# A change to a kernel

A Trainium2 kernel in raw Bass. Each change is traced through the code before it is run; then its result is given, and at the end why.

## The inputs

From the reference program:

~~~python
D_MODEL = 1024
BATCH = 1
SEQ = 256
DEPTH = 2
CHUNK = 64
RET_HEADS = 4
RET_DK = 128
RET_DV = 256
CA_HEADS = 8
CA_DH = 64
CA_LEFT_CHUNKS = 8
REL_CLIP = 256
DA_HEADS = 4
DA_DH = 64
Q_BLOCK = 128
FFN_HIDDEN = -(-8 * D_MODEL // (3 * 256)) * 256
ROPE_THETA = 10000.0
LN_EPS = 1e-5
NEG_INF = -1e30
DEEPNORM_ALPHA = (2.0 * DEPTH) ** 0.25
DEEPNORM_BETA = (8.0 * DEPTH) ** -0.25
N_BRANCHES = 3
RET_QK_W = RET_HEADS * RET_DK
RET_V_W = RET_HEADS * RET_DV
CA_W = CA_HEADS * CA_DH
DA_QK_W = 2 * DA_HEADS * DA_DH
DA_V_W = DA_HEADS * 2 * DA_DH
IN_WIDTHS = (RET_QK_W, RET_QK_W, RET_V_W, RET_V_W, CA_W, CA_W, CA_W, DA_QK_W, DA_QK_W, DA_V_W, N_BRANCHES * D_MODEL)
IN_IS_VALUE = (False, False, True, False, False, False, True, False, False, True, False)
IN_TOTAL = sum(IN_WIDTHS)
D_CONV = 256
CONV_GROUPS = 4
CONV_WIDTH = 3
D_GMLP = 256
GMLP_HEADS = 4
GMLP_HEAD_DIM = D_GMLP // GMLP_HEADS
GMLP_CHUNK = 128
HEAD_DIM = 64
NSA_HEADS = 8
NSA_KV_HEADS = 2
def setup_inputs(seed=0):
    out = dict(first_inputs(seed))
    for name, value in second_inputs(seed + 1).items():
        if name != "x":
            out[name + "_2"] = value
    return out
def setup_inputs(seed=0):
    import zlib
    import numpy as np
    out = dict(_drawn_inputs(seed))
    spreads = {}
    factors = {'ret_norm_g': 8.0,
     'ca_rel_bias': 8.0,
     'da_lambda_q1': 3.632,
     'da_norm_g': 8.0,
     'b_merge': 3.212,
     'ck_b1_2': 3.155}
    for name, (base, spread) in spreads.items():
        noise = np.random.default_rng([zlib.crc32(name.encode()), seed]).standard_normal(out[name].shape)
        drawn = base * np.exp(spread * noise) if base else spread * noise
        out[name] = __import__('jax').numpy.asarray(drawn.astype(out[name].dtype))
    for name, factor in factors.items():
        out[name] = (out[name] * factor).astype(out[name].dtype)
    return out
~~~

## The kernel

This version passes the check below. Parts that the changes do not touch are left out, as marked.

~~~python
from contextlib import ExitStack
import math
import numpy as np
import concourse.bass as bass
from concourse import mybir
from concourse.alu_op_type import AluOpType as ALU
F = mybir.dt.float32
R = mybir.dt.float32r
BF = mybir.dt.bfloat16
ACT = mybir.ActivationFunctionType
AX = mybir.AxisListType.X
DEPTH = 2
D = 1024
S = 256
FF = 2816
ALPHA = (2.0 * DEPTH) ** 0.25
EPS = 1e-5
NEG = -1e30
GC = 0.044715
GS = math.sqrt(2.0 / math.pi)
UNIT = 2048
SHARE1 = 0.4
SHARE2 = 0.95
PART = 1.44
NRAW = 3
NHL = 3
CO = {}
_at = 0
for _n, _w in (("ident", 128), ("cosR", 128), ("sinR", 256), ("cosD", 64), ("sinD", 128), ("decay", 1024),
               ("chunk", 128), ("causal", 128), ("tril", 128), ("am", 30), ("mm", 30), ("own", 2), ("head", 4)):
    CO[_n] = (_at, _at + _w)
    _at += _w
NCONST = _at
def constants():
    c = np.zeros((128, NCONST), np.float32)
    p = np.arange(128)
    def put(name, a):
        c[:, CO[name][0]:CO[name][1]] = a.reshape(128, -1)
    put("ident", np.eye(128))
    for name, d in (("R", 128), ("D", 64)):
        inv = (np.float32(10000.0) ** (-np.arange(0, d, 2, dtype=np.float32) / np.float32(d))).astype(np.float32)
        ang = (np.arange(S, dtype=np.float32)[:, None] * inv[None, :]).astype(np.float32)
        cos = np.cos(ang).astype(np.float32).reshape(2, 128, d // 2).transpose(1, 0, 2)
        sin = np.sin(ang).astype(np.float32).reshape(2, 128, d // 2).transpose(1, 0, 2)
        put("cos" + name, cos)
        put("sin" + name, np.stack([-sin, sin], axis=2))
    lg = np.log1p(-np.exp2(-5.0 - np.arange(4)))
    n = np.arange(S)
    cn, cm = n[None, :] // 64, p[:, None] // 64
    diff = n[None, :] - p[:, None]
    dec = np.zeros((128, 4, S))
    for h in range(4):
        dec[:, h] = np.where(cn >= cm, np.exp(lg[h] * np.where(cn == cm, np.abs(diff), diff)), 0.0)
    put("decay", dec * 128 ** -0.5)
    put("chunk", np.where((p[:, None] >= 64) & (p[None, :] < 64), NEG, 0.0))
    put("causal", np.where(p[:, None] > p[None, :], NEG, 0.0))
    put("tril", np.where(p[None, :] <= p[:, None], 1.0, 0.0))
    t = p[:, None, None] + 128 * np.arange(2)[None, :, None]
    ok = 16 * np.arange(15)[None, None, :] + 31 <= t
    put("am", np.where(ok, 0.0, NEG))
    put("mm", np.where(ok, 1.0, 0.0))
    put("own", np.where(p[:, None] // 60 == np.arange(2)[None, :], 0.5, 0.0))
    put("head", np.where((p[:, None] // 15) % 4 == np.arange(4)[None, :], 1.0, 0.0))
    return c
class Events(dict):
    counting = True
    def __missing__(self, event):
        if event is None or self.counting:
            return None, 0
        raise KeyError(event)
class Signal:
    def __init__(self, sem, step, at):
        self.sem, self.step, self.at, self.count = sem, step, at, 0
    def up(self, *events):
        self.count += self.step
        for x in events:
            self.at[x] = self.sem, self.count
        return self.sem
    @property
    def now(self):
        return self.sem, self.count
class Counted:
    def then_inc(self, sem, n):
        return self
def counted(*a, **k):
    return Counted()
class Engine:
    def __init__(self, e):
        self.e, self.seen = e, {}
        if e is None:
            self.matmul = self.transpose = self.activation = self.tensor_tensor = self.tensor_scalar = counted
            self.scalar_tensor_tensor = self.tensor_reduce = self.tensor_copy = self.bn_stats = self.bn_aggr = counted
            self.reciprocal = self.memset = self.dma_start = counted
    def wait_ge(self, sem, value):
        if self.e is not None and value > self.seen.get(sem, 0):
            self.seen[sem] = value
            self.e.wait_ge(sem, value)
class TensorE(Engine):
    def __init__(self, e):
        super().__init__(e)
        if e is not None:
            self.matmul, self.transpose = e.matmul, e.transpose
class ScalarE(Engine):
    def __init__(self, e):
        super().__init__(e)
# ... lines 106 to 127 left out
        self.full, self.free = ("full", ring.name, n), ("free", ring.name, n)
        self.before = before
# ... lines 130 to 133 left out
    def take(self):
        slot = self.order.pop(0)
        self.n += 1
        u = Use(self, slot, self.n, self.latest[slot])
        self.latest[slot] = u.free
        return u
    def give(self, *uses):
        for u in uses:
            assert u.slot not in self.order
            self.order.append(u.slot)
# ... lines 144 to 160 left out
def mix(a, b, share, all_=True):
# ... lines 162 to 174 left out
    for _ in b if all_ else ():
# ... lines 176 to 204 left out
class Plan:
    def __init__(self, mem, I):
        self.m, self.I = mem, I
# ... lines 208 to 212 left out
        self.PB = Ring("PB", [m["psum"][:, i, :] for i in range(8)])
# ... lines 214 to 223 left out
    def add(self, kind, *args):
        self.steps.append((kind, args))
# ... lines 226 to 237 left out
    def C(self, name):
        return self.m["const"][:, CO[name][0]:CO[name][1]]
# ... lines 240 to 317 left out
def script(P):
    m, I = P.m, P.I
    XT, O1, O2, X = P.XT, P.O1, P.O2, m["x"]
    PB, TH, TM, RT, ER, ET = P.PB, P.TH, P.TM, P.RT, P.ER, P.ET
    C = P.C
    add = P.add
# ... lines 324 to 326 left out
    def turn_split(src, nk, dst, k0, src_events, before, i, out, scale=1.0, taken=()):
# ... lines 328 to 335 left out
    def n_parts(w, r, c0, src, src_events, banks, first, last, after=()):
# ... lines 337 to 346 left out
    def in_halves(pieces, more=lambda: None):
        turn, affine = P.half
        P.half = None
# ... lines 350 to 358 left out
        P.ahead = NHL
        P.tick()
        P.tick()
    def proj_n(w, c0, after=()):
# ... lines 363 to 373 left out
        yield from n_parts(w, 0, c0, XT, [xt_events(v, i) for i in range(2)], b, (True, True), False)
        yield PART
        yield from n_parts(w, 4, c0, XT, [xt_events(v, i) for i in range(2)], b, (False, False), True, after)
        P.res = b
    def t_parts(src, src_events, nk, view, segs, n, ncols, after=()):
# ... lines 379 to 390 left out
        P.res = banks
    def t_unit(*args):
        for _ in t_parts(*args):
            pass
        return P.res
    def t_proj(w, c0, nk=8, cols=256, src=None, src_events=None, after=()):
        segs, n = wk(w, 0, nk, c0, cols)
        if src is None:
            src, src_events = XT, xt_events(P.xv)
        return src, src_events, nk, by_col(nk), segs, n, cols // 128, after
    def proj_t(*args, **kw):
        return t_unit(*t_proj(*args, **kw))
    def first_units(two, more):
        P.ahead = 1
        v = P.xv
        us = [P.unit(segs, UNIT) for segs in two]
        bs = [PB.take() for _ in two]
        def pieces(n, i, parts):
            for p in [q for p in parts for q in (2 * p, 2 * p + 1)]:
                add("first_piece", us[n], bs[n], i, p, xt_i(v, i, p), p == 0 and i == 0, p == 3, i == 1 and p == 3)
        in_halves(pieces, more)
        return bs
    def layer_norm(acc, gb, gb_event, tail, final=False):
# ... lines 414 to 420 left out
        smalls = [(P.small(12), P.small(2), P.small(1), P.small(1)) for _ in range(2)]
# ... lines 422 to 426 left out
        def turn(i):
            banks[i] = [PB.take() for _ in range(2)]
            add("ln_turn", i, banks[i], new)
        def affine(i, between=lambda: None):
            tms = [TM.take() for _ in range(2)]
# ... lines 432 to 452 left out
        P.half = (lambda: turn(1), lambda: affine(1))
# ... lines 454 to 457 left out
    def out_part(w, acc, src_events, c, r=0, ks=(0, 2)):
        segs, n = wk(w, r * 128, 4, c * 512, 512)
        g = P.unit(segs, n, True)
        for n, k0 in enumerate(ks):
# ... lines 462 to 485 left out
    def ffn(f, gate_up, down, scale, before, setup=iter(())):
        v = P.xv
        def up(j, b=None, n=False):
            h = O2[:, :, j % 4, :]
            free = before if j < 4 else ("ht read", f, (j - 4) // 2)
            if b is None:
                b, = t_unit(XT, xt_events(v), 8, by_pair, gate_up(j), UNIT, 2, [("xt read", v, 0)] if j == 21 else [])
            th, tm = TH.take(), TM.take()
            add("ffn_gate", b, th, tm, n, 0.5 * scale / ALPHA)
            PB.give(b)
            TH.give(th)
            if n:
                def turn():
                    tb = PB.take()
                    add("ffn_turn", tb, tm, h, free, ("ht", f, j))
                    PB.give(tb)
                    TM.give(tm)
                P.later(1, turn)
                return
            add("ffn_split", tm, h, free, ("ht", f, j))
            TM.give(tm)
# ... lines 507 to 519 left out
        for j, b in enumerate(first_units([gate_up(0), gate_up(1)], begin)):
# ... lines 521 to 532 left out
        for _ in setup:
            pass
        us = [dn_unit(9)]
        P.ahead = 2
# ... lines 537 to 540 left out
        P.ahead = NHL
        return acc, [lambda d=d, c=c: dn(d, us[d - 9], 1, c) for d in (9, 10) for c in range(2)]
    def score_pair(q, k, js, i, bias, mask, rs, q_events):
        bs, ers = [PB.take() for _ in range(2)], [ER.take() for _ in range(2)]
        K = 128 * (i + 1)
        add("score_pair", bs, [[q[64 * hh:64 * hh + 64, j, i * 128:(i + 1) * 128] for hh in range(2)] for j in js],
            [[k(hh, j)[:, 0:K] for hh in range(2)] for j in js], mask, i, q_events)
        for hh in range(2):
            if bias is not None:
                add("biased", bs[hh], 2, K, bias(hh, js, K), ers[hh], P.small(2), rs[hh])
            else:
                add("soft", bs[hh], 2, K, P.small(2), ers[hh], rs[hh])
        PB.give(*bs)
# ... lines 554 to 567 left out
        K, T = 128 * (i + 1), i + 1
# ... lines 569 to 577 left out
    def weigh(er, er_event, heads, i, ob, first, v_of, odim, v_events, after=()):
        K, T = 128 * (i + 1), i + 1
# ... lines 580 to 582 left out
        P.flip = not P.flip
# ... lines 584 to 611 left out
    def copy_t(banks, dst, t0, scale, before, name):
        for k, b in enumerate(banks):
            add("copy", b, b.ap.rearrange("p (c t) -> p c t", c=2), dst[:, t0 + 2 * k:t0 + 2 * k + 2, :], scale, before, [name])
            PB.give(b)
    def staging(loads, n, o):
        add("stage_in", loads, n, o["tag"])
        def turn():
            b = PB.take()
            col = P.small(n)
            add("stage_turn", b, n, col, o["tag"])
            PB.give(b)
            return col
        return turn
    def first_setup(l, o):
# ... lines 626 to 634 left out
        turn = staging([(rows("b_merge"), 0, 24)] +
                       [(rows(n), 24 + 8 * k, 32 + 8 * k) for k, n in enumerate(("ln1_g", "ln1_b", "ln2_g", "ln2_b"))], 56, o)
# ... lines 637 to 655 left out
    def first(l, o, now, nxt):
# ... lines 657 to 688 left out
        def merge(br, w_br, src, nk, src_events):
            bmh = o["bmh"]
            order = (2, 3, 0, 1) if br == 2 else (0, 1, 2, 3)
            for n, u in enumerate(order):
# ... lines 693 to 704 left out
                elif u % 2 == 0:
                    yield from t_parts(*t_proj(w_br, u * 256, nk=4, cols=512, src=src, src_events=src_events, after=after))
# ... lines 707 to 719 left out
        def retention():
            def head(h):
                b, er = PB.take(), ER.take()
                dh = C("decay")[:, h * 256:(h + 1) * 256]
# ... lines 724 to 738 left out
            return weave([head(h) for h in range(4)], 2)
        def ca_attention():
# ... lines 741 to 745 left out
            def task(i, jp):
# ... lines 747 to 758 left out
                outs = [(hh, ob.ap[64 * hh:64 * hh + 64, j * 128:(j + 1) * 128], v1[:, mt, (2 * j + hh) * 64:(2 * j + hh + 1) * 64],
                         ets[hh].ap[:, (n * T + mt) * 128:(n * T + mt + 1) * 128]) for n, j in enumerate(js) for mt in range(T) for hh in range(2)]
# ... lines 761 to 810 left out
        at = Line()
        mix(chain(linear_b(), lambda: at.mark("B"), at.until("retention"), linear_c(), P.flush, lambda: at.mark("C"),
# ... lines 813 to 815 left out
            chain(retention, lambda: at.mark("retention"), at.until("B"), ca_attention,
                  lambda: at.mark("ca"), at.until("C"), da_attention, lambda: at.mark("da")), SHARE1)
        acc = [[PB.take(), PB.take()] for _ in range(2)]
        for _ in chain(residual(acc, 0), residual(acc, 1), *(out_part(I["w_out"][l], acc, [[("merge split", l, 1)]] * 2, c, 4) for c in range(2))):
            pass
        P.o1_read = ("o1 read", "first", l)
        layer_norm(acc, o["bm"][:, 24:40], ("cols",) + o["tag"], out_end(I["w_out"][l], acc, [[("merge split", l, 0)]] * 2, P.o1_read, 0))
# ... lines 823 to 829 left out
        layer_norm(acc, o["bm"][:, 40:56], ("cols",) + o["tag"], tail)
    def swiglu(l, which, before, setup=iter(())):
        def gate_up(j):
            return [(lambda a, g=g: a.rearrange("p (k g c) -> p k g c", k=8, g=2)[:, :, g, :],
                     I[f"ffn{which}_{n}_2"][l][:, j * 128:(j + 1) * 128].rearrange("(k p) f -> p k f", p=128))
                    for g, n in enumerate(("gate", "up"))]
        f = ("second", l, which)
        return ffn(f, gate_up, I[f"ffn{which}_down_2"][l], 0.5, before, setup)
    def second_setup(l, o):
        P.small_turn()
        o["tag"] = ("second", l)
        def rows(name):
            return I[name][l].rearrange("(r c) -> r c", c=128)
        lns = ("ln1_g_2", "ln1_b_2", "ln2_g_2", "ln2_b_2", "ln3_g_2", "ln3_b_2")
        turn = staging([(rows(n), 12 + 8 * k, 20 + 8 * k) for k, n in enumerate(lns)] +
                       [(I["conv_w_2"][l].rearrange("k (c p) -> (k c) p", p=128), 0, 6), (I["gmlp_b_2"][l], 6, 10),
                        (I["ck_b1_2"][l:l + 1, :], 10, 11), (I["cv_b1_2"][l:l + 1, :], 11, 12)], 60, o)
        gw = RT.take()
        add("second_in", l, gw)
        yield 0.5
        for n, name in enumerate(("ck_w1_2", "cv_w1_2")):
            add("w1_in", l, n, I[name][l].rearrange("(j l) d f -> (l d) j f", l=2))
            yield 0.5
        cols = turn()
        b = PB.take()
        pet = P.small(64)
        add("pe_turn", l, b, pet, gw)
        PB.give(b)
        yield 0.5
        tb = PB.take()
        add("turn_copy", tb, [gw.ap[:, h * 128:(h + 1) * 128] for h in range(4)], [("gw masked", l)], [gw.free],
            m["wt"].rearrange("p (k t) -> p k t", k=4), [("wt read", l - 1)] if l else [("ca read", 1)], [("wt", l)], 1.0)
        PB.give(tb)
        RT.give(gw)
        o.update(cols=cols, pet=pet)
    def second(l, o, nxt):
        cols, pet = o["cols"], o["pet"]
        cols_event = ("cols",) + o["tag"]
        Q, KS, VS, sg, ka = m["q1"], m["k1"], m["vs"], m["sg"], m["ka"]
        acc, tail = swiglu(l, 1, ("ht read", ("first", 1) if l == 0 else ("second", 0, 2), 10))
        layer_norm(acc, cols[:, 12:28], cols_event, tail)
        w_in = I["w_in_2"][l]
        kcs, gts = P.small(15), P.small(48)
        comp = {}
        o1_before = P.o1_read
        def compress(bank):
            add("cmp_blocks", l, bank, ka, pet)
            PB.give(bank)
            yield 1.5
# ... lines 879 to 885 stand in the diff
            PB.give(*bs)
            TM.give(tm)
            yield 1.0
            yr = TM.take()
            add("cmp_tanh", l, xyz, yr)
            yield 1.0
            ob, vb = PB.take(), PB.take()
            add("cmp_out", l, ob, vb, xyz[1], yr, kcs)
            PB.give(ob, vb)
            TM.give(yr)
            yield 1.0
        before_q = [("win read", l - 1)] if l else [("ca read", 1)]
        def lin_q(u):
            segs = [(lambda a, g=g, c=c: a.rearrange("p (k c g d) -> p k c g d", k=8, g=2, c=2)[:, :, c, g, :],
                     w_in[:, 1280 + g * 256 + u * 128 + c * 64:1280 + g * 256 + u * 128 + c * 64 + 64].rearrange("(k p) d -> p k d", p=128))
                    for g in range(2) for c in range(2)]
            yield from t_parts(XT, xt_events(P.xv), 8, by_col(8), segs, UNIT, 2)
            copy_t(P.res, Q, 2 * u, 0.125, before_q, ("q nsa", l, u))
            if u:
                at.mark("q")
            yield PART
        def lin_k():
            segs = [(lambda a, g=g: a.rearrange("p (k g c) -> p k g c", k=8, g=2)[:, :, g, :],
                     w_in[:, 2048 + g * 256:2048 + g * 256 + 128].rearrange("(k p) c -> p k c", p=128)) for g in range(2)]
            yield from t_parts(XT, xt_events(P.xv), 8, by_pair, segs, UNIT, 2)
            copy_t(P.res, KS, 0, 1.0, before_q, ("k nsa", l))
            yield PART
        def lin_v():
            segs = [(lambda a, g=g: a.rearrange("p (k g c) -> p k g c", k=8, g=2)[:, :, g, :],
                     w_in[:, 2176 + g * 256:2176 + g * 256 + 128].rearrange("(k p) c -> p k c", p=128)) for g in range(2)]
            g = P.unit(segs, UNIT, True)
            bk = PB.take()
            for i in range(2):
                for k0 in (0, 4):
                    add("kv_values", g, bk, i, k0, xt_events(P.xv))
                    P.spread(g, 2 * i + k0 // 4)
                    if i == 0 or k0 == 0:
                        yield PART
            add("copy", bk, bk.ap.rearrange("p (i c) -> p i c", i=2), VS[:, :, 0:256], 1.0, before_q, [("v nsa", l)])
            at.mark("v")
            PB.give(bk)
            yield PART
        def lin_cmp():
# ... lines 929 to 958 left out
        def conv():
# ... lines 960 to 965 left out
            for c in range(2):
                add("conv_taps", l, c, yt, cols, cols_event)
# ... lines 968 to 975 left out
        def beside(a, b):
# ... lines 977 to 980 left out
            for _ in b:
                pass
        def gmlp(i):
# ... lines 984 to 998 left out
            add("gmlp_mix", l, i, b, zz, cols, cols_event)
# ... lines 1000 to 1004 left out
        def nsa():
# ... lines 1006 to 1015 left out
            def compressed(i):
                er, mx, rs = ER.take(), P.small(8), P.small(8)
                bs = [PB.take() for _ in range(2)]
                add("cmp_scores", l, i, bs, er, kcs)
                PB.give(*bs)
# ... lines 1021 to 1068 left out
        at = Line()
# ... lines 1070 to 1072 left out
        for _ in proj_n(w_in, 768):
# ... lines 1074 to 1088 left out
        P.o1_read = ("o1 read", "second", l)
        layer_norm(acc, cols[:, 28:44], cols_event, out_end(I["w_out_2"][l], acc, [[("o1 nsa", l, i)] for i in range(2)], P.o1_read, heads=True))
# ... lines 1091 to 1093 left out
        layer_norm(acc, cols[:, 44:60], cols_event, tail, final=l == DEPTH - 1)
    add("start")
    P.o1_read = None
# ... lines 1097 to 1103 left out
    os_ = [{} for _ in range(2 * DEPTH)]
# ... lines 1105 to 1110 left out
class Signals:
    def __init__(self, sems, at):
# ... lines 1113 to 1120 left out
        self.ident, self.rot, self.const, self.gb, self.stage, self.gn, self.lv, self.pes, self.w2, self.w1, self.gw, self.out0, self.out1 = (
            Signal(sems[n], 16, at) for n in ("ident", "rot", "const", "gb", "stage", "gn", "lv", "pes", "w2", "w1", "gw", "out0", "out1"))
SEMS = ["matmul", "high", "act", "low", "vec", "pool", "x0", "x1", "lead0", "lead1", "ident", "rot", "const", "gb", "stage", "gn", "lv", "pes", "w2", "w1", "gw",
# ... lines 1124 to 1128 left out
def sync_engine(e, P, steps, T, s, I, out_ap):
    m = P.m
    prev = {"stage": None, "gn": None}
    def start():
        e.dma_start(P.C("ident"), I["const"][:, 0:128]).then_inc(s.ident.up("ident"), 16)
# ... lines 1134 to 1153 left out
    def first_in(l, lv):
# ... lines 1155 to 1159 left out
        for n, name in enumerate(("da_lambda_q1", "da_lambda_k1", "da_lambda_q2", "da_lambda_k2")):
# ... lines 1161 to 1164 left out
    def second_in(l, gw):
        gn, pes, w2 = m["gn"], m["stage2"], m["w2"]
        e.wait_ge(*T["pe turned", l - 1] if l else (None, 0))
        for n, name in enumerate(("ck_pe_2", "cv_pe_2")):
# ... lines 1169 to 1178 left out
    def w1_in(l, n, src):
        e.wait_ge(*T["w1 read", l - 1] if l else T["da read", 1])
        e.dma_start(m["w1"][:, n, :].rearrange("p (j f) -> p j f", j=16), src).then_inc(s.w1.up(("w1", l)), 16)
    def last_in(l):
        e.wait_ge(*T["ka read", l])
# ... lines 1184 to 1196 left out
def tensor_engine(e, P, steps, T, s):
    m = P.m
    XT, O1, O2 = P.XT, P.O1, P.O2
    ident, ai = P.C("ident"), m["ai"]
    done = s.matmul
    def hl(g, n):
        return m["hl"][:, g % NHL, 0, 0:n], m["hl"][:, g % NHL, 1, 0:n]
    def turn(b, blocks, *events):
        for k, x in enumerate(blocks):
            ins = e.transpose(b.ap[:, k * 128:(k + 1) * 128], x, ident)
        ins.then_inc(done.up(b.full, *events), 1)
    def turn_split(b, blocks, events, taken, dst, before, out, scale):
        e.wait_ge(*T["ident"])
# ... lines 1210 to 1213 left out
    def turn_copy(b, blocks, events, taken, dst, before, out, scale):
        e.wait_ge(*T["ident"])
# ... lines 1216 to 1264 left out
    def ln_turn(i, banks, v):
        X = m["x"]
        for q, b in enumerate(banks):
# ... lines 1268 to 1304 left out
    def score_pair(bs, qs, ks, mask, i, events):
# ... lines 1306 to 1308 left out
        for n in range(2):
            for hh, b in enumerate(bs):
# ... lines 1311 to 1315 left out
        for hh, b in enumerate(bs):
# ... lines 1317 to 1324 left out
    def values(ob, first, et, outs, v_events, after):
# ... lines 1326 to 1330 left out
        for n, (o, vs) in enumerate(outs):
            for mt, v in enumerate(vs):
                x = n * len(vs) + mt
                ins = e.matmul(o, et.ap[:, x * 128:(x + 1) * 128], v, start=mt == 0, stop=mt == len(vs) - 1)
        ins.then_inc(done.up(ob.full, et.free, *after), 1)
    def values_t(ob, ets, outs, first, last, v_events, after):
        if first:
            e.wait_ge(*T[ob.before])
        for et in ets:
            e.wait_ge(*T[et.full])
        for x in v_events:
            e.wait_ge(*T[x])
        for n, (hh, o, v, p) in enumerate(outs):
            ins = e.matmul(o(ob) if callable(o) else o, v, p, start=first and n < 2, stop=last and n >= len(outs) - 2)
        ins.then_inc(done.up(ob.full, *(et.free for et in ets), *after), 1)
    def ret_scores(l, h, b, q, k, dh, er):
        e.wait_ge(*T[b.before])
        for x in (("q ret", l, 1), ("k ret", l, 1)):
            e.wait_ge(*T[x])
        e.matmul(b.ap[:, 0:256], k[:, h, 0:128], q[:, h, :], start=True, stop=True)
        e.matmul(b.ap[:, 256:384], k[:, h, 128:256], q[:, h, 128:256], start=True, stop=True).then_inc(done.up(b.full), 1)
    def ret_values(l, h, ob, er, v0, tm, ss, rs, sg):
        vs = [v0[:, i, h * 256:(h + 1) * 256] for i in range(2)]
        e.wait_ge(*T[ob.before])
        e.wait_ge(*T[er.full])
        e.wait_ge(*T["v ret", l, 1])
        e.matmul(ob.ap[:, 0:256], er.ap[:, 0:128], vs[0], start=True, stop=True)
        e.matmul(ob.ap[:, 256:512], er.ap[:, 128:256], vs[0], start=True, stop=False)
        e.matmul(ob.ap[:, 256:512], er.ap[:, 256:384], vs[1], start=False, stop=True).then_inc(done.up(ob.full, er.free, ("ret read", l)), 1)
    def stage_turn(b, n, col, tag):
        e.wait_ge(*T[b.before])
        e.wait_ge(*T[("stage",) + tag])
        e.transpose(b.ap[:, 0:n], m["stage"][0:n, :], ident[0:n, 0:n]).then_inc(done.up(b.full, ("stage read",) + tag), 1)
    def pe_turn(l, b, pet, gw):
        pes = m["stage2"]
        e.wait_ge(*T[b.before])
        e.wait_ge(*T["pes", l])
        e.transpose(b.ap[:, 0:32], pes[0:32, 0, :], ident[0:32, 0:32])
        e.transpose(b.ap[:, 32:64], pes[0:32, 1, :], ident[0:32, 0:32]).then_inc(done.up(b.full, ("pe turned", l)), 1)
    def cmp_hidden(l, hb, tm):
        ka, w1 = m["ka"], m["w1"]
# ... lines 1372 to 1387 stand in the diff
        e.wait_ge(*T[ob.before])
        e.wait_ge(*T["cmp y", l])
        e.wait_ge(*T["w2", l])
        e.matmul(ob.ap[0:64, 0:15], w2[:, 0, :], y[:, 0:15], start=True, stop=True)
        e.matmul(ob.ap[64:128, 0:15], w2[:, 0, :], y[:, 15:30], start=True, stop=True).then_inc(done.up(ob.full), 1)
        e.wait_ge(*T[vb.before])
        e.wait_ge(*T[yr.full])
        e.matmul(vb.ap[0:120, 0:128].rearrange("p (g d) -> p g d", g=2), yr.ap[:, 0:120], bc(w2[:, 1, :], 1, 2), start=True, stop=True).then_inc(
            done.up(vb.full, yr.free, ("w2 read", l)), 1)
    def gates(l, g, b, tm, x_events):
        hi, lo = (x.rearrange("p (k c) -> p k c", k=8) for x in hl(g, 192))
        e.wait_ge(*T["low", g])
        e.wait_ge(*T[b.before])
        for x in x_events:
            e.wait_ge(*T[x])
        for k in range(8):
            ins = mm3(e, b.ap[0:24, 0:256], [hi[:, k, :], lo[:, k, :]], [XT[:, z, k, :] for z in (0, 1)], k == 0, k == 7)
        ins.then_inc(done.up(b.full, ("used", g)), 1)
    def gates_turn(l, b, tm, gts):
        e.wait_ge(*T[b.before])
        e.wait_ge(*T[tm.full])
        e.transpose(b.ap[:, 0:24], tm.ap[0:24, 0:128], ident[0:24, 0:24])
        e.transpose(b.ap[:, 24:48], tm.ap[0:24, 128:256], ident[0:24, 0:24]).then_inc(done.up(b.full, tm.free), 1)
    def kv_values(g, b, i, k0, x_events):
        hi, lo = (x.rearrange("p (k c) -> p k c", k=8) for x in hl(g, UNIT))
        e.wait_ge(*T["low", g])
        e.wait_ge(*T[b.before])
        for x in x_events:
            e.wait_ge(*T[x])
        for k in range(k0, k0 + 4):
            ins = mm3(e, b.ap[:, i * 256:(i + 1) * 256], [XT[:, z, k, i * 128:(i + 1) * 128] for z in (0, 1)], [hi[:, k, :], lo[:, k, :]],
                      k == 0, k == 7)
        if i and k0:
            ins.then_inc(done.up(b.full, ("used", g)), 1)
    def gmlp_mix(l, i, b, zz, cols, cols_event):
        wt = m["wt"]
        e.wait_ge(*T[b.before])
        e.wait_ge(*T["gmlp v", l, i])
        e.wait_ge(*T["wt", l])
        for h in range(4):
            ins = e.matmul(b.ap[:, h * 64:(h + 1) * 64], wt[:, h * 128:(h + 1) * 128], zz[:, i, 256 + h * 64:256 + (h + 1) * 64], start=True, stop=True)
        ins.then_inc(done.up(b.full, ("wt read", l), ("gmlp read", l)), 1)
    def cmp_scores(l, i, bs, er, kcs):
        Q = m["q1"]
        e.wait_ge(*T["q nsa", l, 1])
        e.wait_ge(*T["kcs", l])
        for j in range(4):
            for hh, b in enumerate(bs):
# ... lines 1436 to 1439 left out
        ins.then_inc(done.up(*(b.full for b in bs)), 1)
    def cmp_turn(l, i, er, tb, et):
        e.wait_ge(*T[tb.before])
        e.wait_ge(*T[er.full])
        e.transpose(tb.ap[0:120, 0:128], er.ap[:, 0:120], ident).then_inc(done.up(tb.full, er.free), 1)
# ... lines 1445 to 1453 left out
    run(steps, dict(turn_split=turn_split, turn_copy=turn_copy, n_part=n_part, n_piece=n_piece, first_piece=first_piece, t_part=t_part,
                    ln_turn=ln_turn, residual=residual, out_piece=out_piece, ffn_turn=ffn_turn, ffn_down=ffn_down, score_pair=score_pair,
                    weigh=weigh, values=values, values_t=values_t, ret_scores=ret_scores, ret_values=ret_values, stage_turn=stage_turn, pe_turn=pe_turn,
                    cmp_hidden=cmp_hidden, cmp_gelu=cmp_gelu, cmp_out=cmp_out, gates=gates, gates_turn=gates_turn, kv_values=kv_values,
                    gmlp_mix=gmlp_mix, cmp_scores=cmp_scores, cmp_turn=cmp_turn, cmp_values=cmp_values))
def scalar_engine(e, P, steps, T, s):
    m = P.m
    X, XT = m["x"], P.XT
    done = s.act
    def masks():
        e.wait_ge(*T["ident"])
        e.activation(m["ai"], P.C("ident"), ACT.Copy).then_inc(done.up("ai"), 1)
    def high(k, n, h=None):
        if h is not None:
            c = slice(h * n // 2, (h + 1) * n // 2)
            e.wait_ge(*T["lead", h])
            e.activation(m["hl"][:, 0, 0, c], m["raw"][:, 0, c], ACT.Copy).then_inc(s.high.up(("lead high", h)), 1)
# ... lines 1471 to 1473 left out
        e.activation(m["hl"][:, k % NHL, 0, 0:n], m["raw"][:, k % NRAW, 0:n], ACT.Copy).then_inc(s.high.up(("high", k)), 1)
    def turn_split(b, blocks, events, taken, dst, before, out, scale):
# ... lines 1476 to 1481 left out
        e.activation(dst[0], src, ACT.Copy, scale=scale).then_inc(done.up(("split high", b.full)), 1)
    def turn_copy(b, blocks, events, taken, dst, before, out, scale):
# ... lines 1484 to 1487 left out
        e.activation(dst, b.ap[:, 0:n * 128].rearrange("p (k t) -> p k t", k=n), ACT.Copy, scale=scale).then_inc(done.up(b.free, *out), 1)
    def copy(b, src, dst, scale, before, out):
# ... lines 1490 to 1492 left out
        e.activation(dst, src, ACT.Copy, scale=scale).then_inc(done.up(b.free, *out), 1)
# ... lines 1494 to 1519 left out
    def split(i, tms, v, c):
        f = tms[c // 2].ap[:, 256 * (c % 2):256 * (c % 2) + 256].rearrange("p (k t) -> p k t", k=2)
        e.activation(XT[:, 0, 2 * c:2 * c + 2, i * 128:(i + 1) * 128], f, ACT.Copy).then_inc(done.up(("xt high", v, i, c)), 1)
# ... lines 1523 to 1534 left out
    def ffn_turn(tb, tm, h, before, out):
        e.wait_ge(*T[tb.full])
        e.wait_ge(*T[before])
        e.activation(h[:, 0], tb.ap[:, 0:256], ACT.Copy).then_inc(done.up(("high",) + out), 1)
    def ffn_split(tm, h, before, out):
        e.wait_ge(*T[tm.full])
        e.wait_ge(*T[before])
        e.activation(h[:, 0], tm.ap[:, 0:256], ACT.Copy).then_inc(done.up(("high",) + out), 1)
# ... lines 1543 to 1550 left out
        for x in range(n):
            ins = e.activation(er.ap[:, x * K:(x + 1) * K], b.ap[:, x * K:(x + 1) * K], ACT.Exp, bias=nm[:, x:x + 1], accum_out=rs[x])
        ins.then_inc(done.up(er.full, b.free), 1)
    def weigh(tb, blocks, er, er_event, et, flip):
        if flip:
            w = len(blocks) * 128
            e.wait_ge(*T[tb.full])
            e.wait_ge(*T[et.before])
            e.activation(et.ap[:, 0:w], tb.ap[:, 0:w], ACT.Copy).then_inc(done.up(et.full, tb.free), 1)
    def merge_gate(b, th, bias, bias_event):
        e.wait_ge(*T[b.full])
        e.wait_ge(*T[th.before])
        e.wait_ge(*T[bias_event])
        for c in range(2):
            ins = e.activation(th.ap[:, c * 256:(c + 1) * 256], b.ap[:, c * 256:(c + 1) * 256], ACT.Tanh, bias=bias[:, c:c + 1], scale=0.5)
        ins.then_inc(done.up(th.full, b.free), 1)
    def merge_split(l, u, mt, dst):
        e.wait_ge(*T["merged", l, u])
        e.wait_ge(*T["branch read", l, 0 if u >= 2 else 2])
        e.activation(dst[0], mt.rearrange("p (c t) -> p c t", c=2), ACT.Copy, scale=0.5 / ALPHA).then_inc(done.up(("merge high", l, u)), 1)
    def ret_values(l, h, ob, er, v0, tm, ss, rs, sg):
        e.wait_ge(*T[ob.full])
        e.wait_ge(*T[tm.before])
        for i in range(2):
            if i:
                e.wait_ge(*done.now)
            e.activation(tm.ap[:, 0:256], ob.ap[:, i * 256:(i + 1) * 256], ACT.Square, accum_out=ss[:, i:i + 1]).then_inc(
                done.up(("ret squares", l, h)), 1)
    def da_norm(l, ob, ss, rs, tm):
        e.wait_ge(*T[ob.full])
        e.wait_ge(*T[tm.before])
        for j in range(4):
            if j:
                e.wait_ge(*done.now)
            e.activation(tm.ap[:, 0:128], ob.ap[:, j * 128:(j + 1) * 128], ACT.Square, accum_out=ss[:, j:j + 1]).then_inc(
                done.up(("da squares", ob.n)), 1)
    def first_lambda(l, lv, lp, le, nlam, lam_init):
        e.wait_ge(*T["lambda sums", l])
        e.activation(le, lp, ACT.Exp).then_inc(done.up(("lambda exp", l)), 1)
# ... lines 1590 to 1597 stand in the diff
        e.activation(xyz[2], xyz[1], ACT.Tanh, scale=GS).then_inc(done.up(("cmp tanh", l)), 1)
    def cmp_out(l, ob, vb, y, yr, kcs):
        e.wait_ge(*T[ob.full])
        e.activation(kcs, ob.ap[:, 0:15], ACT.Copy, scale=0.5).then_inc(done.up(("kcs", l), ob.free), 1)
    def gates(l, g, b, tm, x_events):
        e.wait_ge(*T[b.full])
        e.wait_ge(*T[tm.before])
        e.activation(tm.ap[0:24, 0:256], b.ap[0:24, 0:256], ACT.Tanh, scale=0.5).then_inc(done.up(tm.full, b.free), 1)
    def conv_split(l, yt, dst, before):
        e.wait_ge(*T["conv", l])
        e.wait_ge(*T[before])
        e.activation(dst[0], yt.ap.rearrange("p (c t) -> p c t", c=2), ACT.Copy, scale=1.0 / ALPHA).then_inc(done.up(("conv high", l)), 1)
    def gmlp_cubic(l, i, b, t1):
        e.wait_ge(*T[b.full])
        e.wait_ge(*T[t1.before])
        e.activation(t1.ap, b.ap, ACT.Square).then_inc(done.up(("gmlp square", l, i)), 1)
    def gmlp_tanh(l, i, b, t1, th):
        e.wait_ge(*T["gmlp cubic", l, i])
        e.wait_ge(*T[th.before])
        e.activation(th.ap, t1.ap, ACT.Tanh, scale=GS).then_inc(done.up(), 1)
        e.wait_ge(*done.now)
        e.activation(t1.ap, b.ap, ACT.Copy, scale=0.5).then_inc(done.up(("gmlp tanh", l, i), b.free), 1)
    def cmp_exp(l, i, er):
        e.wait_ge(*T["cmp shifted", l, i])
        e.activation(er.ap[:, 0:120], er.ap[:, 0:120], ACT.Exp).then_inc(done.up(("cmp exp", l, i)), 1)
    run(steps, dict(masks=masks, high=high, turn_split=turn_split, o_split=turn_split, turn_copy=turn_copy, copy=copy, silu_gate=silu_gate, ln_norm=ln_norm,
                    ln_affine=ln_affine, ln_affine2=ln_affine2, ffn_gate=ffn_gate, ffn_turn=ffn_turn, ffn_split=ffn_split, soft=soft, biased=biased,
                    weigh=weigh, merge_gate=merge_gate, merge_split=merge_split, ret_values=ret_values, da_norm=da_norm,
                    first_lambda=first_lambda, cmp_hidden=cmp_hidden, cmp_tanh=cmp_tanh, cmp_out=cmp_out, gates=gates, conv_split=conv_split,
                    gmlp_cubic=gmlp_cubic, gmlp_tanh=gmlp_tanh, cmp_exp=cmp_exp))
def pool_engine(e, P, steps, T, s):
    done = s.pool
    def inverse_root(dst, src, scale, eps, n, event):
        e.tensor_scalar(src, src, scale, eps, ALU.mult, ALU.add).then_inc(done.up(), 1)
        e.wait_ge(*T["mhalf"])
        e.wait_ge(*done.now)
        e.tensor_tensor(dst, src, P.m["mhalf"][:, 0:n], ALU.pow).then_inc(done.up(event), 1)
    def ln_stats(i, acc, small, v):
        e.wait_ge(*T["mhalf"])
        e.wait_ge(*T["mv", v, i])
# ... lines 1638 to 1651 left out
def vector_engine(e, P, steps, T, s):
    m = P.m
    X, XT, C = m["x"], P.XT, P.C
    done = s.vec
# ... lines 1656 to 1659 left out
    def masks():
        e.wait_ge(*T["ident"])
        e.wait_ge(*T["const"])
        e.tensor_copy(m["maskb"][:, 0, :], C("ident")).then_inc(done.up(), 1)
        e.tensor_copy(m["maskb"][:, 1, :], C("chunk")).then_inc(done.up(), 1)
        e.tensor_copy(m["maskb"][:, 2, :], C("causal")).then_inc(done.up("masks"), 1)
# ... lines 1666 to 1680 left out
    def rotate(b, i, nh, dh, t1, t2):
        cos, sin = ("cosR", "sinR") if dh == 128 else ("cosD", "sinD")
        pv, a1, a2 = (x.rearrange("p (h s d) -> p h s d", h=nh, s=2) for x in (b.ap, t1.ap, t2.ap))
        cv = bc(bc(C(cos).rearrange("p (i d) -> p i d", i=2)[:, i, :], 1, 2), 1, nh)
        sv = C(sin).rearrange("p (i s d) -> p i s d", i=2, s=2)
# ... lines 1686 to 1752 left out
        ga, up, tha, tma = b.ap[:, 0:256], b.ap[:, 256:512], th.ap[:, 0:256], tm.ap[:, 0:256]
# ... lines 1754 to 1799 left out
    def scale(ers, rs, rc, gate, K):
# ... lines 1801 to 1809 left out
        for hh, er in enumerate(ers):
# ... lines 1811 to 1845 left out
        e.wait_ge(*T["merge high", l, u])
        low_part(dst, mt.rearrange("p (c t) -> p c t", c=2), 0.5 / ALPHA).then_inc(done.up(("merge split", l), ("merge split", l, u // 2)), 1)
    def stage_turn(b, n, col, tag):
        e.wait_ge(*T[b.full])
        e.tensor_copy(col, b.ap[:, 0:n]).then_inc(done.up(b.free, ("cols",) + tag), 1)
    def first_scale(l, bm, bmh, lam_init, tag):
        e.wait_ge(*T[("cols",) + tag])
        e.tensor_scalar(bmh, bm[:, 0:24], 0.5, None, ALU.mult).then_inc(done.up(("cols2",) + tag), 1)
        e.wait_ge(*T["gn", "first", l])
        e.tensor_scalar(gn[:, 0:256], gn[:, 0:256], 0.5, None, ALU.mult).then_inc(done.up(), 1)
        e.tensor_scalar(gn[:, 256:384], gn[:, 256:384], 1.0 - lam_init, None, ALU.mult).then_inc(done.up(("gn half", l)), 1)
    def first_lambda(l, lv, lp, le, nlam, lam_init):
        lvv = lv.ap[:, 0:256].rearrange("p (a b d) -> p a b d", a=2, b=2)
        e.wait_ge(*T[lv.full])
        e.tensor_tensor(lvv[:, :, 0, :], lvv[:, :, 0, :], lvv[:, :, 1, :], ALU.mult).then_inc(done.up(), 1)
        e.wait_ge(*done.now)
        e.tensor_reduce(lp, lvv[:, :, 0, :], AX, ALU.add).then_inc(done.up(("lambda sums", l), lv.free), 1)
        e.wait_ge(*T["lambda exp", l])
        e.tensor_tensor(nlam, le[:, 1:2], le[:, 0:1], ALU.subtract).then_inc(done.up(), 1)
        e.wait_ge(*done.now)
        e.tensor_scalar(nlam, nlam, lam_init, None, ALU.subtract).then_inc(done.up(("lambda", l)), 1)
    def first_bias(l):
        e.wait_ge(*T["bias in", l])
        e.memset(P.BT[0:64, :, 0:64], NEG).then_inc(done.up(("bias", l)), 1)
    def pe_turn(l, b, pet, gw):
        e.wait_ge(*T[b.full])
        e.tensor_copy(pet, b.ap[:, 0:64]).then_inc(done.up(("pet", l), b.free), 1)
        e.wait_ge(*T[gw.full])
        g = gw.ap.rearrange("p (h q) -> p h q", h=4)
        e.tensor_tensor(g, g, bc(C("tril"), 1, 4), ALU.mult).then_inc(done.up(("gw masked", l)), 1)
    def cmp_blocks(l, bank, ka, pet):
        e.wait_ge(*T[bank.full])
        e.wait_ge(*T["pet", l])
        e.wait_ge(*(T["ka read", l - 1] if l else T["ca read", 1]))
        for n in range(2):
            src = bank.ap[:, 256 * n:256 * n + 256].rearrange("p (t s) -> p s t", s=16)
            kv = ka[:, 480 * n:480 * n + 480].rearrange("p (j g n) -> p j g n", j=16, g=2)
            for g in range(2):
                for par in range(2):
                    for a in range(2):
                        ins = e.tensor_tensor(kv[64 * par:64 * par + 64, 8 * a:8 * a + 8, g, :], src[64 * g:64 * g + 64, par::2, a:a + 15],
                                              bc(pet[64 * g:64 * g + 64, 32 * n + par + 16 * a:32 * n + 16 * a + 16:2], 2, 15), ALU.add)
        ins.then_inc(done.up(("ka", l), bank.free), 1)
    def cmp_gelu(l, bs, tm, xyz, col, cols_event):
        x, y, z = xyz
        e.wait_ge(*T[bs[1].full])
        e.wait_ge(*T[cols_event])
        for n, b in enumerate(bs):
            e.tensor_scalar(x[:, 30 * n:30 * n + 30], b.ap[:, 0:30], col[:, n:n + 1], None, ALU.add).then_inc(done.up(b.free), 1)
        e.wait_ge(*done.now)
        e.tensor_tensor(y, x, x, ALU.mult).then_inc(done.up(), 1)
        e.wait_ge(*done.now)
        e.tensor_scalar(y, y, GC, 1.0, ALU.mult, ALU.add).then_inc(done.up(), 1)
        e.wait_ge(*done.now)
        e.tensor_tensor(y, y, x, ALU.mult).then_inc(done.up(("cmp cubic", l)), 1)
    def cmp_tanh(l, xyz, yr):
        x, y, z = xyz
        e.wait_ge(*T["cmp tanh", l])
        e.scalar_tensor_tensor(y, z, 1.0, x, ALU.add, ALU.mult).then_inc(done.up(("cmp y", l)), 1)
        e.wait_ge(*done.now)
        e.wait_ge(*T[yr.before])
        e.tensor_copy(yr.ap[:, 0:120].rearrange("p (g r n) -> p g r n", g=2, r=4),
                      bc(y[:, 30:60].rearrange("p (g n) -> p g n", g=2), 2, 4)).then_inc(done.up(yr.full), 1)
    def cmp_out(l, ob, vb, y, yr, kcs):
        e.wait_ge(*T[vb.full])
        e.wait_ge(*T["const"])
        e.wait_ge(*T["vb read", l - 1] if l else T["ca read", 1])
        e.tensor_tensor(m["vb"].rearrange("p (g d) -> p g d", g=2), vb.ap[0:120, 0:128].rearrange("p (g d) -> p g d", g=2),
                        bc(C("own")[0:120, :], 2, 64), ALU.mult).then_inc(done.up(("vb", l), vb.free), 1)
    def gates_turn(l, b, tm, gts):
        e.wait_ge(*T[b.full])
        e.tensor_scalar(gts, b.ap[:, 0:48], 0.5, 0.5, ALU.mult, ALU.add).then_inc(done.up(("gates", l), b.free), 1)
    def conv_gate(l, bcg, hs):
        e.wait_ge(*T["zpad"])
        e.wait_ge(*T[hs.full])
        e.wait_ge(*T[bcg.full])
        e.wait_ge(*(T["conv", l - 1] if l else (None, 0)))
        e.tensor_tensor(m["zb"][:, :, 2:258], hs.ap.rearrange("p (c t) -> p c t", c=2), bcg.ap.rearrange("p (c t) -> p c t", c=2), ALU.mult).then_inc(
            done.up(("conv z", l), bcg.free, hs.free), 1)
    def conv_taps(l, c, yt, cols, cols_event):
        z = m["zb"]
        e.wait_ge(*T["conv z", l])
        e.wait_ge(*T[cols_event])
        e.wait_ge(*T[yt.before])
        ya = yt.ap[:, c * 256:(c + 1) * 256]
        e.tensor_scalar(ya, z[:, c, 2:258], cols[:, 4 + c:5 + c], None, ALU.mult).then_inc(done.up(), 1)
        for k in (1, 0):
            e.wait_ge(*done.now)
            e.scalar_tensor_tensor(ya, z[:, c, k:k + 256], cols[:, 2 * k + c:2 * k + c + 1], ya, ALU.mult, ALU.add).then_inc(done.up(("conv taps", l)), 1)
    def conv_end(l, bb, yt):
        e.wait_ge(*T[bb.full])
# ... lines 1937 to 1963 left out
    def gmlp_mix(l, i, b, zz, cols, cols_event):
        e.wait_ge(*T[b.full])
        e.wait_ge(*T[cols_event])
        for h in range(4):
            u = zz[:, i, h * 64:(h + 1) * 64]
            e.scalar_tensor_tensor(u, b.ap[:, h * 64:(h + 1) * 64], cols[:, 6 + h:7 + h], u, ALU.add, ALU.mult).then_inc(
                done.up(b.free, ("gmlp u", l, i)), 1)
    def cmp_scores(l, i, bs, er, kcs):
# ... lines 1972 to 1974 left out
        for hh, b in enumerate(bs):
            e.wait_ge(*T[b.full])
            e.tensor_tensor(ev[:, 4 * hh:4 * hh + 4, :], b.ap[:, 0:60].rearrange("p (h n) -> p h n", h=4),
                            bc(C("am")[:, 15 * i:15 * i + 15], 1, 4), ALU.add).then_inc(done.up(b.free), 1)
# ... lines 1979 to 1984 left out
    def cmp_mask(l, i, er, rs, gts):
# ... lines 1986 to 1989 left out
        e.tensor_tensor(ev, ev, bc(C("mm")[:, 15 * i:15 * i + 15], 1, 8), ALU.mult).then_inc(done.up(), 1)
# ... lines 1991 to 1996 left out
    def cmp_turn(l, i, er, tb, et):
        e.wait_ge(*T[tb.full])
        e.wait_ge(*T[et.before])
        e.tensor_tensor(et.ap[0:120, :].rearrange("p (j q) -> p j q", j=4), bc(tb.ap[0:120, 0:128], 1, 4), bc(C("head")[0:120, :], 2, 128),
                        ALU.mult).then_inc(done.up(et.full, tb.free), 1)
    run(steps, dict(start=start, masks=masks, low=low, turn_split=turn_split, o_split=turn_split, scale=scale, rotate=rotate, silu_gate=silu_gate, ln_stats=ln_stats,
# ... lines 2003 to 2005 left out
                    first_lambda=first_lambda, first_bias=first_bias, pe_turn=pe_turn, cmp_blocks=cmp_blocks, cmp_gelu=cmp_gelu, cmp_tanh=cmp_tanh, cmp_out=cmp_out,
                    gates_turn=gates_turn, conv_gate=conv_gate, conv_taps=conv_taps, conv_end=conv_end, conv_split=conv_split, gmlp_cubic=gmlp_cubic, gmlp_gelu=gmlp_gelu, gmlp_norm=gmlp_norm, gmlp_mix=gmlp_mix, cmp_scores=cmp_scores, cmp_max=cmp_max, cmp_mask=cmp_mask,
                    cmp_turn=cmp_turn))
def build(nc, I, out_ap):
    with ExitStack() as ctx:
# ... lines 2011 to 2030 left out
        m["w1"] = qkv.rearrange("p (n c) -> p n c", n=2)
# ... lines 2032 to 2034 left out
        m["ka"] = m["gb"].rearrange("p a c -> p (a c)")[:, 0:960]
        m["vb"] = m["gb"].rearrange("p a c -> p (a c)")[0:120, 960:1088]
        sems = {k: ctx.enter_context(nc.semaphore("s_" + k)) for k in SEMS}
        P = Plan(m, I)
        script(P)
        steps = P.settled()
        T = Events()
# ... lines 2042 to 2047 left out
        T.counting = False
# ... lines 2049 to 2061 left out
def kernel(**inputs):
# ... lines 2063 to 2066 left out
    for name in _INS:
        a = np.ascontiguousarray(inputs[name])
# ... lines 2069 to 2076 left out
~~~

## The check

Each version is built for the chip and then run in the instruction-level simulator with its race detector on. The run must end, and the outputs must be finite and agree with the reference within bounds. A version can fail by a data race, a semaphore race, a deadlock, NaN or inf, wrong values, a read of memory that it has not written, or a refusal by the build. The simulator fills memory that was never written with NaN and refuses most reads of bytes that still belong to an earlier tile.

## Change 1, to the kernel above

~~~diff
--- before.py
+++ after.py
@@ -879,7 +879,7 @@
             hb, tm = PB.take(), TM.take()
             add("cmp_hidden", l, hb, tm)
             PB.give(hb)
-            yield 2.0
+            yield 1.0
             bs = [PB.take() for _ in range(2)]
             xyz = [P.small(60) for _ in range(3)]
             add("cmp_gelu", l, bs, tm, xyz, cols[:, 10:12], cols_event)
@@ -1372,16 +1372,20 @@
         e.wait_ge(*T[hb.before])
         e.wait_ge(*T["ka", l])
         e.wait_ge(*T["w1", l])
-        for j in range(16):
-            for n in range(2):
-                ins = e.matmul(hb.ap[32 * n:32 * n + 30, 0:128], ka[:, 480 * n + j * 30:480 * n + (j + 1) * 30], w1[:, n, j * 128:(j + 1) * 128],
-                               start=j == 0, stop=j == 15)
+        for j in range(0, 16, 2):
+            for h in range(2):
+                for n in range(2):
+                    q = 32 * (2 * n + h)
+                    ins = e.matmul(hb.ap[q:q + 30, 0:128], ka[:, 480 * n + (j + h) * 30:480 * n + (j + h + 1) * 30],
+                                   w1[:, n, (j + h) * 128:(j + h + 1) * 128], start=j == 0, stop=j == 14, tile_position=(0, q))
         ins.then_inc(done.up(hb.full, ("ka read", l), ("w1 read", l)), 1)
     def cmp_gelu(l, bs, tm, xyz, col, cols_event):
         e.wait_ge(*T[tm.full])
         for n, b in enumerate(bs):
             e.wait_ge(*T[b.before])
-            ins = e.transpose(b.ap[:, 0:30], tm.ap[32 * n:32 * n + 30, 0:128], ident[32 * n:32 * n + 30, 32 * n:32 * n + 30])
+            for h in range(2):
+                q = 32 * (2 * n + h)
+                ins = e.matmul(b.ap[:, 0:30], tm.ap[q:q + 30, 0:128], ident[q:q + 30, q:q + 30], start=h == 0, stop=h == 1, tile_position=(q, 0))
         ins.then_inc(done.up(bs[0].full, bs[1].full, tm.free), 1)
     def cmp_out(l, ob, vb, y, yr, kcs):
         w2 = m["w2"]
@@ -1590,8 +1594,8 @@
     def cmp_hidden(l, hb, tm):
         e.wait_ge(*T[hb.full])
         e.wait_ge(*T[tm.before])
-        for n in range(2):
-            ins = e.activation(tm.ap[32 * n:32 * n + 30, 0:128], hb.ap[32 * n:32 * n + 30, 0:128], ACT.Copy)
+        for q in range(0, 128, 32):
+            ins = e.activation(tm.ap[q:q + 30, 0:128], hb.ap[q:q + 30, 0:128], ACT.Copy)
         ins.then_inc(done.up(tm.full, hb.free), 1)
     def cmp_tanh(l, xyz, yr):
         e.wait_ge(*T["cmp cubic", l])
~~~

### Trace

**Step 1. The hunks.**
- Hunk 1, `compress`: `yield 2.0` becomes `yield 1.0` after `cmp_hidden`; this is a weight for the interleaving.
- Hunk 2a, TensorE `cmp_hidden`: 32 matmuls into `hb` now go to four partition groups `q` = 0, 32, 64, 96, with `tile_position=(0, q)`, `start=j == 0`, `stop=j == 14`.
- Hunk 2b, TensorE `cmp_gelu`: one transpose per bank becomes two accumulating matmuls against `ident`, with `tile_position=(q, 0)`, both into `b.ap[:, 0:30]`.
- Hunk 3, ScalarE `cmp_hidden`: two copies from `hb` to `tm` become four, at partitions `q:q + 30`.
- No semaphore increment or wait is added or removed.

**Step 2. Operands of `cmp_hidden`.** The old chunk index `j` becomes `j + h`.
- j=0, h=0: n=0 gives q=0, `ka[:, 0:30]`, `w1[:, 0, 0:128]`; n=1 gives q=64, `ka[:, 480:510]`.
- j=0, h=1: n=0 gives q=32, `ka[:, 30:60]`, `w1[:, 0, 128:256]`; n=1 gives q=96, `ka[:, 510:540]`.
- j=6, h=1, n=0: q=32, `ka[:, 210:240]`, `w1[:, 0, 896:1024]`.
- j=14, h=1, n=1: q=96, `ka[:, 930:960]`, `w1[:, 1, 1920:2048]`.

`m["ka"]` has 960 columns and `w1_in` fills 16 chunks per n, so the last trip ends on the edge. Each (n, chunk) pair is used once: even chunks in quadrant 2n, odd chunks in quadrant 2n+1. The waits on `hb.before`, `("ka", l)` and `("w1", l)` still precede the loop.

**Step 3. Do four groups in one bank clear each other's bits?** At j=0 each of the four matmuls has `start=True` and writes 30 partitions from q. The Trainium skill, "PSUM — Partial Sum Buffer", states that the zero region is the bank times the quadrants the matmul writes, and that groups in different quadrants are independent. With M=30 each clear covers partitions q to q+31 only. Trips j=2 to 14 add seven more terms per quadrant, and `stop` falls on j=14, the last value of `range(0, 16, 2)`. All 32 use row position 0 with K=128, so they differ by column tile only, and the same page allows column tiles in one bank together. The column position equals the output's start partition in every trip. The sums are sound.

**Step 4. The ScalarE copies.** q runs 0, 32, 64, 96; each copy reads `hb.ap[q:q + 30, 0:128]`, exactly what step 2 wrote, after `e.wait_ge(*T[hb.full])`. `hb.full` is raised by the last matmul, and matmuls complete in program order. Partitions 30-31, 62-63, 94-95 and 126-127 are neither written nor read. The four writes to `tm` are disjoint and follow `T[tm.before]`. `tm.full` and `hb.free` ride on the fourth copy, the last of a FIFO queue. `TM` tiles are used with all 128 partitions elsewhere, as in `tm.ap[:, 0:256]`, so `96:126` is in bounds.

**Step 5. Values of `cmp_gelu`.** A matmul gives `lhsT.T @ rhs`. With `lhsT = tm.ap[q:q + 30, 0:128]` and `rhs = ident[q:q + 30, q:q + 30]`, a 30×30 identity block, the output is [128, 30], the transpose of that block.
- n=0, `bs[0]`: h=0, q=0, start; h=1, q=32, accumulate.
- n=1, `bs[1]`: h=0, q=64, start; h=1, q=96, accumulate.

The first matmul writes 128 partitions, clears all four quadrants of the bank and sets the bits on columns 0:30; the second adds. Executed one after the other, even plus odd chunks give the old sum, and the vector `cmp_gelu` reads `b.ap[:, 0:30]` as before. Both operands start at partition q, which matches the row position. `ident` is a slice of `const`, loaded at `start` and waited on by TensorE in `turn_split` long before. The dtypes of `tm` and `const` are declared in lines left out; the removed transpose took the same two tensors.

**Step 6. Are the two matmuls into one bank ordered?** The code for n=0 is: `e.wait_ge(*T[b.before])`, matmul at `tile_position=(0, 0)` into `bs[0].ap[:, 0:30]`, matmul at `tile_position=(32, 0)` into the same `bs[0].ap[:, 0:30]`. The wait sits outside the `h` loop. The h=0 matmul has no `then_inc`, and no `wait_ge` stands between h=0 and h=1; the only increment is `ins.then_inc(done.up(bs[0].full, bs[1].full, tm.free), 1)` on the fourth matmul.

K=30 at rows 0 and 32 means two different row tiles. The Trainium skill, "TensorE: Matmul & The Clock Gate", states that matmuls in distinct row groups run concurrently, starting about 4 ns apart. Program-order start and end therefore do not keep their writes apart in time. The Trainium skill, "PSUM — Partial Sum Buffer", states that different row tiles may not access one bank at once, that software must synchronise them, and that two such writes of one tiling mode into one bank and quadrant raise error 1004 from 4 fp32 columns per matmul. Here each writes 30 columns over all four quadrants, the very same bytes.

The old code had rows 0 and 32 as well, but into `bs[0]` and `bs[1]`, two banks from separate `PB.take()` calls. The new code puts rows 0 and 32 into `bs[0]`, and rows 64 and 96 into `bs[1]`. Nothing printed orders either pair: this is a PSUM bank conflict between two TensorE writes, first met at l=0 in `bs[0]`, and present in the instruction stream on every schedule.

**Step 7. Neighbours across n.** The h=1 matmul of n=0 (row 32, `bs[0]`) and the h=0 matmul of n=1 (row 64, `bs[1]`) target different banks, so their overlap is harmless. The first matmul of `cmp_gelu` waits on `tm.full`, which follows `hb.full`, so a bank reused from `hb` is finished; `b.before` covers its last reader.

**Step 8. The yield.** The smaller weight shifts which steps of the other stream fall between `cmp_hidden` and `cmp_gelu`. Ring slots carry their own `before` event from `self.latest[slot]`, and event counts are recomputed in the counting pass, so waits follow the new order. `P.small` and `mix` are in lines left out. `hb` is given back before the yield and `tm` is held across it, one `TM` slot for a shorter span. `ka read` and `w1 read` still ride on the last matmul of `cmp_hidden`.

**Step 9. Legality at build.** Positions 0, 32, 64 and 96 are the allowed tile starts, and each matches its operands by steps 3 and 5. Outputs are fp32 in PSUM, 128 and 30 columns, inside one 2 KiB bank. The printed lines show no operand that the hardware rules forbid; a builder check on the row-tile pair cannot be seen here.

**Step 10. Forecast.** Indices, accumulation flags, copies and semaphores close. One fault remains: in `cmp_gelu`, two row-tiled matmuls write the same PSUM bank and bytes back to back with no semaphore between them. It is certain on every schedule and comes before any wrong value it could cause. The race detector is expected to report it as a PSUM bank conflict at the h=1 matmul into `bs[0]` of layer 0. A refusal at build ranks second, and a pass needs the detector to accept queue order across row tiles.

Verdict before the run: it fails with a data race (chance of passing: 22 in 100).

### Result

The version failed with a data race.

~~~text
PsumBankConflict: PSUM bank conflict (core 0): PE WRITE(ps) and the earlier PE WRITE(ps) both use PSUM bank 3, partitions 0-31, and nothing orders them: the earlier instruction is PE instruction #8320 and engine PE is only synchronized with PE instructions through #8281. PSUM collision: two Tensor Engine matmuls from different row tiles (stationary operands at SBUF partitions 0 and 32, tiling mode 32x128) write the same PSUM bank quadrant (partitions 0-127 and 0-127) without ordering. The PE array runs different row tiles of one tiling mode concurrently; on trn2 this is NRT error 1004 (PSUM_COLLISION) at 4 or more fp32 columns per matmul and silently wrong sums at 1-2 columns.
Prior Instruction I-9840 :  PE Matmult wait:S[s_act]>=391 out=[dt.float32@ps_set+1536:[[4096, 128], [1, 30]]] in=[dt.float32@cst_set:[[2178, 30], [1, 30]], dt.float32@tm_set+2048:[[2560, 30], [1, 128]]] start_tensor_calc=True stop_tensor_calc=False tile_size=(32, 128) tile_position=(0, 0) 
Current Instruction I-9841 :  PE Matmult out=[dt.float32@ps_set+1536:[[4096, 128], [1, 30]]] in=[dt.float32@cst_set+69728:[[2178, 30], [1, 30]], dt.float32@tm_set+83968:[[2560, 30], [1, 128]]] start_tensor_calc=False stop_tensor_calc=True tile_size=(32, 128) tile_position=(32, 0) 
~~~

## Trying a fix

Step 6 found this fault: I-9840 and I-9841 are the `h` = 0 and `h` = 1 matmuls of `cmp_gelu` at `tile_position` (0, 0) and (32, 0), both into bank 3. The `n` = 1 pair, rows 64 and 96, needs the same completion wait.

~~~diff
--- before.py
+++ after.py
@@ -1386,4 +1386,7 @@
             for h in range(2):
                 q = 32 * (2 * n + h)
+                if h:
+                    ins.then_inc(done.up(), 1)
+                    e.wait_ge(*done.now)
                 ins = e.matmul(b.ap[:, 0:30], tm.ap[q:q + 30, 0:128], ident[q:q + 30, q:q + 30], start=h == 0, stop=h == 1, tile_position=(q, 0))
         ins.then_inc(done.up(bs[0].full, bs[1].full, tm.free), 1)
~~~

Each `h` = 0 matmul now raises `s.matmul` on completion, and TensorE waits for that count before `h` = 1, so both pairs are ordered. Two increments are added per layer, four over two layers; the counting pass calls the same `done.up()`, so later counts shift alike. TensorE waits only on its own earlier work, so no cycle arises. What remains is a later fault that the first stop hid, in layer 1 or in the values. Chance of passing: 88 in 100.

The patched version passed the check.

The run confirms that a completion wait inside each pair ends the conflict, and with it the run reaches correct values; the patched version was not run on a chip. It cures the fault, keeping the four column tiles, the accumulating pairs and `yield 1.0`. It gives up the overlap inside each pair. The wait for `n` = 0 also holds back the `n` = 1 matmuls, which use another bank. No run tested the `n` = 1 wait alone. What the try says of the counting pass rests partly on lines of `build` that are left out; the passing run agrees with it.

## Why change 1 failed

The rule is in the message and agrees with the PSUM page cited in step 6: different row tiles of one tiling mode run concurrently, and software must order their writes into one bank and quadrant, even inside one accumulation group. At 30 columns the conflict would harm a chip too. Before the change, each transpose of `cmp_gelu` wrote a bank of its own, so the differing rows needed no wait.

The trace in hindsight. Step 6 decided it, naming the very pair reported. The first result settles the doubts of steps 9 and 10: the build accepted the row-tiled pair, and the detector does not accept queue order across row tiles of one tiling mode that write one bank and quadrant. It shows step 5's unprinted dtypes as float32 for both operands. Steps 5, 8 and 9 rested partly on left-out lines. The second pair, rows 64 and 96 into `bs[1]`, is not in the message and likely has the same conflict (the first run stopped at the pair before it, and the patched run had its wait). The patched version keeps both pairs, each with a wait, and the column tiles and `yield 1.0` that steps 3 and 8 cleared.

To carry over. When a change puts matmuls on different row tiles, by `tile_position` or by the partitions at which their operands start, list the PSUM bank and quadrants each one writes. Two row tiles of one tiling mode writing one bank and quadrant need a wait or an explicit drain between them, or a change that removes the pair, such as separate banks or one matmul over the joint contraction, even within one accumulation group.
